# A change to a kernel

A Trainium2 kernel in raw Bass for eight cores. Each change is traced through the code before it is run; then its result is given, and at the end why.

## The inputs

From the reference program:

~~~python
D_MODEL = 1024
BATCH = 1
SEQ = 1024
DEPTH = 1
CHUNK = 64
D_MIX = D_MODEL
D_CONV = D_MIX // 2
CONV_WIDTH = 3
N_HEADS = 8
HEAD_DIM = (D_MIX - D_CONV) // N_HEADS
D_ATTN = N_HEADS * HEAD_DIM
ROT_DIM = HEAD_DIM // 4
ROPE_THETA = 500000.0
IDX_HEADS = 4
IDX_DIM = 64
IDX_ROT_DIM = IDX_DIM // 4
INDEX_TOPK = 256
Q_BLOCK = 128
EPS = 1e-6
SPLIT_SIZES = (
    D_CONV, D_CONV, D_CONV, D_CONV,
    D_ATTN, D_ATTN, D_ATTN, D_ATTN,
    IDX_HEADS * IDX_DIM, IDX_DIM, IDX_HEADS,
)
PROJ_DIM = sum(SPLIT_SIZES)
kernel_name = "hybrid_shortconv_dsa_sandwich"
_drawn_inputs = setup_inputs
def setup_inputs(seed: int = 0) -> dict:
    key = jax.random.key(seed)
    ks = jax.random.split(key, 7)
    x = jax.random.normal(ks[0], (BATCH, SEQ, D_MODEL), jnp.float32)
    norm_pre_g = 1.0 + 0.05 * jax.random.normal(ks[1], (DEPTH, D_MODEL), jnp.float32)
    w_in = jax.random.normal(ks[2], (DEPTH, D_MODEL, PROJ_DIM), jnp.float32) * (D_MODEL ** -0.5)
    conv_w = jax.random.normal(ks[3], (DEPTH, CONV_WIDTH, D_CONV), jnp.float32) * (CONV_WIDTH ** -0.5)
    w_out = jax.random.normal(ks[4], (DEPTH, D_MIX, D_MODEL), jnp.float32) * (D_MIX ** -0.5)
    norm_post_g = 1.0 + 0.05 * jax.random.normal(ks[5], (DEPTH, D_MODEL), jnp.float32)
    return {"x": x, "norm_pre_g": norm_pre_g, "w_in": w_in, "conv_w": conv_w,
            "w_out": w_out, "norm_post_g": norm_post_g}
def setup_inputs(seed=0):
    import zlib
    import numpy as np
    out = dict(_drawn_inputs(seed))
    spreads = {}
    factors = {}
    for name, (base, spread) in spreads.items():
        noise = np.random.default_rng([zlib.crc32(name.encode()), seed]).standard_normal(out[name].shape)
        drawn = base * np.exp(spread * noise) if base else spread * noise
        out[name] = __import__('jax').numpy.asarray(drawn.astype(out[name].dtype))
    for name, factor in factors.items():
        out[name] = (out[name] * factor).astype(out[name].dtype)
    return out
~~~

## The kernel

This version passes the check below. Parts that the changes do not touch are left out, as marked.

~~~python
from contextlib import ExitStack
import numpy as np
import concourse.bass as bass
from concourse import mybir
F32 = mybir.dt.float32
F32R = mybir.dt.float32r
BF16 = mybir.dt.bfloat16
I32 = mybir.dt.int32
I16 = mybir.dt.int16
U16 = mybir.dt.uint16
ALU = mybir.AluOpType
ACT = mybir.ActivationFunctionType
CORES = 8
P = 128
SEQ, DM = 1024, 1024
TILES = SEQ // P
KB = DM // P
HALF = 512
CHUNK = 64
TOPK = 256
HEADS, HD = 8, 64
IH = 4
ROT = 16
RH = ROT // 2
DC = 512
CB = DC // P
TAPS = 3
HALO = TAPS - 1
OWN = P + HALO
IQC = IH * HD + IH
# ... lines 31 to 34 left out
SCALE = HD ** -0.5
IDX_SCALE = (HD ** -0.5) * (IH ** -0.5)
# ... lines 37 to 40 left out
Q_BLOCK, H_BLOCK, C_BLOCK, ZA_BLOCK, ZC_BLOCK, B_BLOCK = range(6)
BLOCK_COL = {"q": 4 * DC, "h": 0, "c": 2 * DC, "zc": 3 * DC, "b": DC, "za": 7 * DC}
Q_UNITS = tuple(range(2, 6))
# ... lines 44 to 67 stand in the diff
LOGITS = [(h, n) for h in range(IH) for n in range(2)]
def build(nc, t_in, out):
    ctx = ExitStack()
    base = [(nc.sbuf_base + 63) // 64 * 64]
    size = {F32: 4, F32R: 4, BF16: 2, I32: 4}
    def place(name, shape, dt, at=None):
        n = (size[dt] * int(np.prod(shape[1:])) + 31) // 32 * 32
        off = base[0] if at is None else at
        if at is None:
            base[0] += n
        assert off + n <= nc.sbuf_usable_end, (name, off, n, nc.sbuf_usable_end)
        return nc.alloc_sbuf_tensor_at(name, shape, dt, offset=off), off, off + n
    def sem(name):
        return ctx.enter_context(nc.semaphore(name))
    with ctx:
        xh, X, _ = place("xh", [P, KB, SEQ], F32R)
        xl, o_xl, x_end = place("xl", [P, KB, SEQ], F32R)
        xraw, _, _ = place("xraw", [P, KB, SEQ], F32, o_xl)
        KH, o_KH, _ = place("KH", [P, PAIRS, SEQ], F32R)
        KL, o_KL, _ = place("KL", [P, PAIRS, SEQ], F32R)
        KS, _, _ = place("KS", [P, PAIRS, SEQ], F32, o_KH)
        Kf, _, _ = place("Kf", [P, PAIRS, SEQ], F32, o_KL)
        sq, _, e = place("sq", [P, 2, SEQ], F32, o_KL)
        diag, _, _ = place("diag", [P, TILES, P], F32, o_KL)
# ... lines 92 to 114 stand in the diff
        sqj, _, _ = place("sqj", [P, DM], F32, o_kd)
        x_first, _, _ = place("x_first", [P, SEQ], F32, o_kd)
        kt, _, _ = place("kt", [P, SEQ], I32, o_kd)
        adm2, _, _ = place("adm2", [P, SEQ], F32, o_kd)
# ... lines 119 to 124 left out
        gp = small("gp", KB)
        taps, _, _ = place("taps", [P, CB, TAPS], F32)
        r2_diag, r2b = small("r2_diag", OWN), small("r2b", OWN)
        cosq, sinq = small("cosq", RH), small("sinq", RH)
        stdT, rstd = small("stdT", TILES), small("rstd", TILES)
# ... lines 130 to 133 left out
        cnt, below, ge, cm, cand = (small(n, 1) for n in ("cnt", "below", "ge", "cm", "cand"))
# ... lines 135 to 137 left out
        r1, r2 = small("r1", HEADS * RH), small("r2", HEADS * RH)
        wi2, _, e = place("wi2", [P, KB, P], F32R, o_V)
        kiraw, _, e = place("kiraw", [P, KB, HD], F32, e)
        iqh, o_iqh, e = place("iqh", [P, KB, IQC], F32R, e)
        iql, o_iql, e = place("iql", [P, KB, IQC], F32R, e)
        sq_third, _, _ = place("sq_third", [P, SEQ], F32, o_iqh)
        squares = (sq[:, 0, :], sq[:, 1, :], sq_third[:])
        iqraw, _, _ = place("iqraw", [P, KB, IQC], F32, o_iql)
        kk, o_kk, e = place("kk", [P, SEQ], F32, e)
        assert e <= o_V + (TILES - 1) * 2 * 4 * DC
        ks, _, _ = place("ks", [P, SEQ], F32, o_KL + (PAIRS - 1) * 4 * SEQ)
        kc, _, _ = place("kc", [P, SEQ], F32, o_kd)
        kiH, _, e = place("kiH", [P, SEQ], F32R, o_V)
        rl, _, e = place("rl", [P, 2, HALF], F32, e)
        adm, _, e = place("adm", [P, SEQ], F32, e)
        qiH, _, e = place("qiH", [P, IH, P], F32R, e)
        qiL, _, e = place("qiL", [P, IH, P], F32R, e)
        iq, _, e = place("iq", [P, (IH + 1) * HD], F32, e)
# ... lines 156 to 169 stand in the diff
        tz, _, e = place("tz", [P, DC], F32, e)
        gz, _, e = place("gz", [P, DC], F32, e)
        ga, _, e = place("ga", [P, DC], F32, e)
        yc, _, e = place("yc", [P, CB, P], F32, e)
        yf, _, e = place("yf", [P, PAIRS, P], F32, e)
        other, _, e = place("other", [P, 2, P], F32, e)
        yTh, _, e = place("yTh", [P, KB, P], F32R, e)
        yTl, _, e = place("yTl", [P, KB, P], F32R, e)
        assert e <= x_end
        oS, _, e = place("oS", [P, DM], F32, o_Pr)
        sqo, _, e = place("sqo", [P, DM], F32, e)
        xr, _, _ = place("xr", [P, DM], F32, o_xo)
        gP, _, _ = place("gP", [P, DM], F32, o_xo + 4 * DM)
        banks = ctx.enter_context(nc.psum_tensor("banks", [P, 8, HALF], F32))
# ... lines 184 to 194 stand in the diff
        x_first_loaded = [sem(f"x_first_loaded{n}") for n in range(2)]
        ki_w_loaded = [sem(f"ki_w_loaded{a}") for a in range(2)]
        iq_w_loaded = [sem(f"iq_w_loaded{a}") for a in range(2)]
# ... lines 198 to 205 stand in the diff
                half, second = divmod(K_UNITS.index(n), 2)
                return (S["k_psum"], 4 * half + 4) if second else (S["k_half"], half + 1)
            if n in V_UNITS:
                return (S["v_unit"], n - V_UNITS[0] + 1) if n < V_UNITS[-1] else (S["v_psum"], TILES)
            if n in OUT_UNITS:
                return S["out_unit"], n - OUT_UNITS[0] + 1
            b, j = next((b, us.index(n)) for b, us in OWN_UNITS.items() if n in us)
            return (S["own_unit"], 3 * b + j + 1) if j < 3 else (S["own_psum"], b + 1)
        def place_of(n):
            return n % RING if n < FIRST_TAIL else TAIL_PLACES[(n - FIRST_TAIL) % len(TAIL_PLACES)]
        def unit_raw(n):
            a = place_of(n)
            return wraw[:, a, :] if a < RING else more_raw[a - RING][:]
        def unit_lo(n):
            a = place_of(n)
            return wlo[:, a, :] if a < RING else more_lo[a - RING][:]
        def unit_hi(n):
# ... lines 223 to 232 stand in the diff
        def _(sp):
            def load_unit(n):
                if place_of(n) >= RING and n < FIRST_TAIL + len(TAIL_PLACES):
                    sp.wait_ge(*((S["bias_ready"], 1) if place_of(n) == RING else (S["k_rope"], 3 * PAIRS)))
                elif n >= RING:
                    sp.wait_ge(*released(max(m for m in range(n) if place_of(m) == place_of(n))))
                sp.dma_start(unit_raw(n), t_in["units"][n]).then_inc(unit_loaded[place_of(n)], 16)
            def load_x(k):
                sp.dma_start(xraw[:, k, :], t_in["xT"][k]).then_inc(x_loaded[k], 16)
            with nc.allow_non_contiguous_dma(reason="small tables"):
                sp.dma_start(x_first[:, 0:HALF], t_in["xT"][0][:, 0:HALF]).then_inc(x_first_loaded[0], 16)
                sp.dma_start(gp[:], t_in["gains"]).then_inc(S["gp_loaded"], 16)
                sp.dma_start(kiraw[:, 0:4, :], t_in["w_ki"][:, 0:4, :]).then_inc(ki_w_loaded[0], 16)
                sp.dma_start(x_first[:, HALF:SEQ], t_in["xT"][0][:, HALF:SEQ]).then_inc(x_first_loaded[1], 16)
                load_unit(0)
                for k in (1, 2, 3):
                    load_x(k)
                sp.dma_start(kiraw[:, 4:8, :], t_in["w_ki"][:, 4:8, :]).then_inc(ki_w_loaded[1], 16)
# ... lines 251 to 257 stand in the diff
                sp.dma_start(halo_row[0:HALO, :], t_in["halo_rows"]).then_inc(S["halo_loaded"], 16)
                for n in range(2, 5):
                    load_unit(n)
                sp.dma_start(rotC[:], t_in["rot"][0]).then_inc(S["tables_loaded"], 16)
                sp.dma_start(rotS[:], t_in["rot"][1]).then_inc(S["tables_loaded"], 16)
                sp.dma_start(cosq[:], t_in["rot_own"][0]).then_inc(S["tables_loaded"], 16)
                sp.dma_start(sinq[:], t_in["rot_own"][1]).then_inc(S["tables_loaded"], 16)
                sp.dma_start(taps[:], t_in["taps"]).then_inc(S["taps_loaded"], 16)
                load_unit(5)
                load_unit(6)
                sp.wait_ge(S["iq_psum"], 1)
# ... lines 269 to 300 left out
        def _(pool):
# ... lines 302 to 308 left out
            g.affine_select(out=ident[:], in_=ident[:], compare_op=ALU.not_equal, fill=1.0, base=0,
                            pattern=[[-1, P]], channel_multiplier=1).then_inc(S["ident_ready"], 1)
# ... lines 311 to 325 stand in the diff
                g.tensor_tensor(KS[:, b, :], KS[:, b, :], rotS[:], ALU.mult).then_inc(S["k_rope"], 1)
# ... lines 327 to 354 stand in the diff
            def three(acc, lh, ll, rh, rl_, first, last):
                mm(acc, lh, rh, start=first, stop=False)
                mm(acc, lh, rl_, start=False, stop=False)
                return mm(acc, ll, rh, start=False, stop=last)
            def k_job(cb, n, k, unit, kk_):
                wh = unit_hi(unit).rearrange("p (k c) -> p k c", k=4)[:, kk_, (cb % 2) * P:(cb % 2 + 1) * P]
                wl = unit_lo(unit).rearrange("p (k c) -> p k c", k=4)[:, kk_, (cb % 2) * P:(cb % 2 + 1) * P]
                cols = slice(n * HALF, (n + 1) * HALF)
                return three(pb[3 + 2 * (cb % 2) + n], wh, wl, xh[:, k, cols], xl[:, k, cols], k == 0, k == KB - 1)
# ... lines 364 to 366 left out
            for k in range(KB):
# ... lines 368 to 375 left out
                for n in range(2):
                    pe.wait_ge(S["x_lo"], 2 * k + n + 1 if k < 2 else k + 3)
                    cols = slice(n * HALF, (n + 1) * HALF)
# ... lines 379 to 386 left out
                for cb in range(2):
                    for n in range(2):
                        i = k_job(cb, n, k, k // 4, k % 4)
                        if k == KB - 1:
                            i.then_inc(S["k_psum"], 1)
                        elif k == 3 and cb == n == 1:
                            i.then_inc(S["k_half"], 1)
            pe.wait_ge(S["diag_ready"], 1)
            for n, b in enumerate((2, 7)):
                mm(pb[b], ones[:], diag[:, 4 * n:4 * n + 4, :].rearrange("p t s -> p (t s)"), start=True, stop=True).then_inc(S["rbc_psum"], 1)
            pe.wait_ge(S["rbc_ready"], 1)
            pe.wait_ge(S["xo_lo"], 1)
            for k in range(KB):
# ... lines 400 to 406 stand in the diff
                pe.wait_ge(*unit_is_split(n))
                hi, lo = unit_hi(n), unit_lo(n)
# ... lines 409 to 426 stand in the diff
                own_unit(Q_BLOCK, j, 7)
            def k_second(k):
                unit = K_UNITS[2 + k // 4]
                if k % 4 == 0:
                    pe.wait_ge(*unit_is_split(unit))
                for cb in (2, 3):
                    for n in range(2):
                        if k == 0:
                            pe.wait_ge(S["k_raw"], 2 * (cb - 2) + n + 1)
# ... lines 436 to 449 left out
            for j, (h, n) in enumerate(LOGITS):
                if j >= 3:
                    pe.wait_ge(S["relu_ready"], j - 2)
                cols = slice(n * HALF, (n + 1) * HALF)
# ... lines 454 to 465 left out
            def v_step(t, k):
# ... lines 467 to 474 left out
                rows = slice(t * P, (t + 1) * P)
# ... lines 476 to 478 left out
                cols = slice((k % 2) * HALF, (k % 2 + 1) * HALF)
                i = three(pb[b], xh[:, k, rows], xl[:, k, rows], unit_hi(n)[:, cols], unit_lo(n)[:, cols], k == 0, k == KB - 1)
                if k == KB - 1:
                    i.then_inc(S["v_psum"], 1)
                elif t == TILES - 1 and k % 2 == 1:
                    i.then_inc(S["v_unit"], 1)
            for t in range(TILES - 2):
                for k in range(KB):
                    v_step(t, k)
            for k in range(KB):
                for t in (TILES - 2, TILES - 1):
                    v_step(t, k)
            for kind, *at in PE_STEPS:
                a = at[0] if at else None
# ... lines 493 to 503 stand in the diff
                        pe.wait_ge(S["gated"], 2)
                    if a in CONV_BANK:
                        conv_unit(a, j)
                    else:
                        own_unit(a, j, 7)
                if kind == "S":
                    b0 = 5 * (a % 2)
                    blk, r = a // 2, HD * (a % 2)
# ... lines 512 to 518 stand in the diff
                    for n in range(2):
                        cols = slice(n * HALF, (n + 1) * HALF)
                        i = three(pb[b0 + n], QTh[r:r + HD, blk, :], QTl[r:r + HD, blk, :], KH[r:r + HD, blk, cols], KL[r:r + HD, blk, cols], True, True)
                    i.then_inc(S["s_psum"], 1)
# ... lines 523 to 529 stand in the diff
                        for jj in range(4):
                            j = 4 * hf + jj
                            i = nc.tensor.transpose(pb[2 + hf][:, jj * P:(jj + 1) * P], Pr[:, a % 2, j * P:(j + 1) * P], ident[:])
                        i.then_inc(S["t_psum"], 1)
                if kind == "O":
                    pe.wait_ge(S["t_lo"], a + 1)
                    if a % 2:
                        pe.wait_ge(S["o_summed"], a)
# ... lines 538 to 544 stand in the diff
                               PT[:, a % 2, j, :, :].rearrange("p s r -> p (s r)"), start=(j == 0), stop=(j == TILES - 1))
                    if a % 2:
                        pe.wait_ge(S["ga_scaled"], a + 1)
                        i = nc.tensor.transpose(pb[4][:, 2 * P:3 * P], ga[:, (a // 2) * P:(a // 2 + 1) * P], ident[:])
                    i.then_inc(S["o_psum"], 1)
                if kind == "Y":
                    pe.wait_ge(S["gated"], 3)
                    for b in range(CB):
                        i = nc.tensor.transpose(pb[7][:, b * P:(b + 1) * P], gz[:, b * P:(b + 1) * P], ident[:])
                    i.then_inc(S["gzT_psum"], 1)
                if kind == "F":
# ... lines 556 to 560 left out
                    for hf in range(2):
                        cols = slice(hf * HALF, (hf + 1) * HALF)
# ... lines 563 to 568 left out
        def _(act):
# ... lines 570 to 578 left out
            for k in range(KB):
                if k == 0:
                    for n in range(2):
                        cols = slice(n * HALF, (n + 1) * HALF)
# ... lines 583 to 589 left out
                if k == 1:
                    act.wait_ge(x_loaded[1], 16)
                    A(squares[1], xraw[:, 1, :], ACT.Square).then_inc(S["squares"], 1)
                    for n in range(2):
                        cols = slice(n * HALF, (n + 1) * HALF)
                        A(xh[:, 1, cols], xraw[:, 1, cols], ACT.Copy, scale=gp[:, 1:2]).then_inc(S["x_hi"], 1)
                    A(squares[0], x_first[:], ACT.Square).then_inc(S["squares"], 1)
                if k >= 2:
                    act.wait_ge(x_loaded[k], 16)
                    A(xh[:, k, :], xraw[:, k, :], ACT.Copy, scale=gp[:, k:k + 1]).then_inc(S["x_hi"], 1)
                    if k >= 3:
                        act.wait_ge(S["sq_step"], max(k - 3, 1))
                    A(squares[k % 3], xraw[:, k, :], ACT.Square).then_inc(S["squares"], 1)
# ... lines 603 to 610 stand in the diff
                A(iqh[:, 4 * a:4 * a + 4, :], iqraw[:, 4 * a:4 * a + 4, :], ACT.Copy).then_inc(S["iqw_hi"], 1)
            for n in (2, 3, 4):
# ... lines 613 to 615 left out
            A(sqj[:], xrow[:], ACT.Square, accum_out=ss[:, 0:1]).then_inc(S["own_squares"], 1)
            act.wait_ge(S["halo_loaded"], 16)
            act.wait_ge(S["own_squares"], 1)
            A(sqj[0:HALO, :], halo_row[0:HALO, :], ACT.Square, accum_out=ss[0:HALO, 1:2]).then_inc(S["own_squares"], 1)
            act.wait_ge(S["own_squares"], 2)
            A(std[:], ss[:], ACT.Sqrt, bias=eps[:], scale=1.0 / DM).then_inc(S["std_ready"], 1)
# ... lines 622 to 637 left out
            for n in range(2):
                cols = slice(n * HALF, (n + 1) * HALF)
# ... lines 640 to 654 left out
            def task(s):
                if s[0] == "H":
                    round_unit(int(s[1:]))
                if s[0] == "K":
                    b = int(s[1:])
                    act.wait_ge(S["k_rope"], 3 * b + 3)
                    A(KH[:, b, :], Kf[:, b, :], ACT.Copy).then_inc(S["k_hi"], 1)
                if s == "B":
                    act.wait_ge(S["r2_psum"], 1)
                    A(r2b[:], pb[7][:, 0:OWN], ACT.Copy).then_inc(S["r2_ready"], 1)
                if s[0] == "Q":
                    act.wait_ge(S["qT_psum"], 1)
                    A(QTh[:].rearrange("p b s -> p (b s)"), pb[7], ACT.Copy).then_inc(S["qT_hi"], 1)
                if s[0] == "V":
                    t = int(s[1:])
# ... lines 670 to 676 stand in the diff
            act.wait_ge(S["key_step"], 11)
            for step in range(2 * BITS + 1):
                for s in TASKS.get(step, ()):
                    task(s)
                if step == BITS:
                    act.wait_ge(S["search_step"], 1)
                    A(kd[:], key[:].bitcast(I16)[:, 1::2], ACT.Identity, bias=need[:], scale=65536.0).then_inc(S["kd_ready"], 1)
                if step < 2 * BITS:
                    low = step >= BITS
                    count(step, key[:, HALF:SEQ] if low else key[:, HALF:SEQ].bitcast(I16)[:, 1::2])
                if step == 2 * BITS - 1:
                    act.wait_ge(S["cand_ready"], 2 * BITS + 2)
                    act.wait_ge(S["below_ready"], 2 * BITS)
                    act.wait_ge(S["sel_step"], 3 * 2 * BITS)
                    A(junk[:], key[:], ACT.Sign, scale=-1.0, bias=cand[:], accum_out=below[:]).then_inc(S["below_ready"], 1)
            for kind, *at in ACT_STEPS:
                a = at[0] if at else None
                if kind == "v":
# ... lines 695 to 706 stand in the diff
                if kind == "tc":
                    act.wait_ge(S["own_psum"], ZC_BLOCK + 1)
                    act.wait_ge(S["gated"], 1)
                    A(tz[:], pb[7], ACT.Tanh, scale=half_rstd[:]).then_inc(S["tz_ready"], 1)
                if kind == "e":
                    act.wait_ge(S["s_masked"], a + 1)
                    A(Pr[:, a % 2, :], Pr[:, a % 2, :], ACT.Exp, bias=nmax[:, a:a + 1], scale=-1.0, accum_out=rsum[:, a:a + 1]).then_inc(S["p_ready"], 1)
                if kind == "t":
                    if a >= 2:
                        act.wait_ge(S["o_psum"], a - 1)
                    act.wait_ge(S["t_psum"], 2 * a + 2)
# ... lines 718 to 724 left out
                if kind == "y":
                    act.wait_ge(S["y_conv"], 1)
                    A(yTh[:, 0:CB, :], yc[:], ACT.Copy).then_inc(S["yc_hi"], 1)
            nc.scalar.preload_act_table(ACT.Sqrt)
            act.wait_ge(S["t_lo"], HEADS)
            act.wait_ge(S["ya_lo"], PAIRS)
            for n in range(2):
                act.wait_ge(S["out_psum"], n + 1)
                A(sqo[:, n * HALF:(n + 1) * HALF], pb[n], ACT.Square, accum_out=sso[:, n:n + 1]).then_inc(S["out_sq"], 1)
            act.wait_ge(S["out_step"], 1)
            A(stdo[:], sso[:, 2:3], ACT.Sqrt, bias=eps[:], scale=1.0 / DM).then_inc(S["out_std"], 1)
            act.wait_ge(S["out_ready"], 2)
            nc.scalar.dma_start(out[:, HALF:DM], oS[:, HALF:DM]).then_inc(S["stored"], 16)
# ... lines 738 to 746 stand in the diff
                v = src.rearrange("p (h d) -> p h d", d=HD)
                x1, x2 = v[:, :, 0:RH], v[:, :, RH:ROT]
                a, b = (r[:, 0:heads * RH].rearrange("p (h d) -> p h d", d=RH) for r in (r1, r2))
                V.tensor_tensor(a, x2, s, ALU.mult).then_inc(st, 1)
                V.tensor_tensor(b, x1, s, ALU.mult).then_inc(st, 1)
                dve.wait_ge(st, 2)
                V.tensor_tensor(x1, x1, c, ALU.mult).then_inc(st, 1)
                V.tensor_tensor(x2, x2, c, ALU.mult).then_inc(st, 1)
                dve.wait_ge(st, 4)
                V.tensor_tensor(x1, x1, a, ALU.subtract).then_inc(st, 1)
# ... lines 757 to 771 left out
                    V.tensor_tensor(wlo[:, 0, 0:FIRST], wraw[:, 0, 0:FIRST], whi[:, 0, 0:FIRST].bitcast(F32), ALU.subtract).then_inc(S["first_lo"], 1)
# ... lines 773 to 781 left out
                    V.tensor_tensor(sqsum[:], squares[0] if k == 1 else sqsum[:], squares[k % 3], ALU.add).then_inc(S["sq_step"], 1)
# ... lines 783 to 793 left out
            V.tensor_tensor(halo_rstd2[:], rstd_own[:, 1:2], rstd_own[:, 1:2], ALU.mult).then_inc(S["own_rstd"], 1)
# ... lines 795 to 800 left out
            for n in range(2):
                dve.wait_ge(S["ki_tmp"], n + 1)
                cols = slice(n * HALF, (n + 1) * HALF)
# ... lines 804 to 807 left out
            V.tensor_tensor(kk[0:HD, :], kk[0:HD, :], rbc[0:HD, :], ALU.mult).then_inc(S["ki_raw"], 1)
            dve.wait_ge(S["ki_raw"], 1)
            def scale_k(j):
                b, n = divmod(j, 2)
                cols = slice(n * HALF, (n + 1) * HALF)
                dve.wait_ge(S["k_psum"], j + 1)
                if j == 0:
                    dve.wait_ge(S["rbc_psum"], 2)
                    dve.wait_ge(S["own_squares"], 2)
                V.tensor_tensor(Kf[:, b, cols], pb[3 + 2 * (b % 2) + n], rbc[:, cols], ALU.mult).then_inc(S["k_raw"], 1)
# ... lines 818 to 823 stand in the diff
                scale_k(j)
            dve.wait_ge(S["tables_loaded"], 64)
            dve.wait_ge(S["ki_swapped"], 32)
            V.tensor_tensor(ks[0:ROT, :], ks[0:ROT, :], rotS[0:ROT, :], ALU.mult).then_inc(S["ki_rope"], 1)
            dve.wait_ge(S["ki_rope"], 2)
            V.tensor_tensor(kk[0:ROT, :], kc[0:ROT, :], ks[0:ROT, :], ALU.add).then_inc(S["ki_rope"], 2)
            dve.wait_ge(S["iq_ready"], 1)
            V.memset(iq[:, IH * HD:(IH + 1) * HD], 0.0)
            rotate(iq[:, 0:IH * HD], IH, S["iq_rope"])
            for n in range(2):
                cols = slice(n * HALF, (n + 1) * HALF)
# ... lines 835 to 840 left out
            V.tensor_scalar(r2_diag[:, HALO:OWN], ident[:], own, own, ALU.mult, ALU.mult).then_inc(S["r2_built"], 1)
            V.tensor_scalar(r2_diag[:, 0:HALO], ident[:, 0:HALO], halo_rstd2[:], None, ALU.mult).then_inc(S["r2_built"], 1)
# ... lines 843 to 856 left out
            V.scalar_tensor_tensor(key[:], key[:], 0.0, adm[:], ALU.add, ALU.min).then_inc(KEY_STEP, 1)
            dve.wait_ge(KEY_STEP, 9)
            V.tensor_scalar(kt[:], key[:].bitcast(I32), 31, 0x7fffffff, ALU.arith_shift_right, ALU.bitwise_and).then_inc(KEY_STEP, 1)
            dve.wait_ge(KEY_STEP, 10)
            V.tensor_tensor(key[:].bitcast(I32), key[:].bitcast(I32), kt[:], ALU.bitwise_xor).then_inc(KEY_STEP, 1)
            dve.wait_ge(KEY_STEP, 11)
            def task(s):
                if s[0] == "R":
# ... lines 865 to 870 stand in the diff
            SM = S["search_step"]
            sm = 0
            V.memset(cand[:], -0.5).then_inc(S["cand_ready"], 1)
            for step in range(2 * BITS + 1):
                for s in TASKS.get(step, ()):
                    task(s)
                if step == BITS:
                    dve.wait_ge(S["cand_ready"], BITS + 1)
                    V.tensor_scalar(need[:], cand[:], -65536.0, None, ALU.mult).then_inc(SM, 1)
# ... lines 880 to 884 left out
                    dve.sem_inc(S["cand_ready"], 1)
# ... lines 886 to 899 left out
                V.scalar_tensor_tensor(cand[:], ge[:], width, cm[:], ALU.mult, ALU.add).then_inc(S["cand_ready"], 1)
# ... lines 901 to 908 left out
            dve.wait_ge(S["below_ready"], 2 * BITS + 1)
            V.tensor_scalar(need[:], mC[:, SEQ - 1:SEQ], below[:], 0.5, ALU.add, ALU.mult).then_inc(st, 1)
            dve.wait_ge(st, at + 3)
            V.scalar_tensor_tensor(mE[:], mC[:], need[:], mE[:], ALU.is_le, ALU.mult).then_inc(st, 1)
            dve.wait_ge(st, at + 4)
            V.scalar_tensor_tensor(mE[:], key[:], cand[:], mE[:], ALU.is_le, ALU.subtract).then_inc(st, 1)
            dve.wait_ge(st, at + 5)
            dve.wait_ge(S["adm2_loaded"], 16)
            V.scalar_tensor_tensor(bias[:], mE[:], -BIG, adm2[:], ALU.mult, ALU.min).then_inc(S["bias_ready"], 1)
# ... lines 918 to 939 stand in the diff
                    for tap, to in ((2, cv), (1, cv1), (0, cv2)):
                        V.tensor_tensor(to[:], u[:, :, tap:tap + P], taps[:, :, tap:tap + 1].to_broadcast((P, CB, P)), ALU.mult).then_inc(CS, 1)
                    dve.wait_ge(CS, 2)
                    V.tensor_tensor(cv[:], cv[:], cv1[:], ALU.add).then_inc(CS, 1)
                    dve.wait_ge(CS, 4)
                    V.tensor_tensor(cv[:], cv[:], cv2[:], ALU.add).then_inc(CS, 1)
                if kind == "ga":
                    dve.wait_ge(S["tz_ready"], 1)
                    V.scalar_tensor_tensor(ga[:], tz[:], 1.0, pb[7], ALU.add, ALU.mult).then_inc(S["gated"], 1)
                    dve.wait_ge(S["gated"], 1)
                    V.tensor_scalar(ga[:], ga[:], half_rstd[:], None, ALU.mult).then_inc(S["ga_ready"], 1)
                if kind == "gz":
                    dve.wait_ge(S["tz_ready"], 2)
                    V.scalar_tensor_tensor(gz[:], tz[:], 1.0, pb[7], ALU.add, ALU.mult).then_inc(S["gated"], 1)
# ... lines 954 to 956 left out
                    V.scalar_tensor_tensor(gz[:], pb[7], half_rstd2[:], gz[:], ALU.mult, ALU.mult).then_inc(S["gated"], 1)
# ... lines 958 to 977 left out
                if kind == "o":
                    rows = slice(HD * (a % 2), HD * (a % 2) + HD)
# ... lines 980 to 994 left out
                    V.tensor_tensor(yc[:].rearrange("p b s -> p (b s)"), pb[7], cv[:].rearrange("p b s -> p (b s)"), ALU.mult).then_inc(S["y_conv"], 1)
# ... lines 996 to 1000 left out
            for n in range(2):
                cols = slice(n * HALF, (n + 1) * HALF)
# ... lines 1003 to 1010 left out
            for n in range(2):
                cols = slice(n * HALF, (n + 1) * HALF)
# ... lines 1013 to 1059 left out
~~~

## The check

Each version is built for the chip and then run in the instruction-level simulator with its race detector on. The run must end, and the outputs must be finite and agree with the reference within bounds. A version can fail by a data race, a semaphore race, a deadlock, NaN or inf, wrong values, a read of memory that it has not written, or a refusal by the build. The simulator fills memory that was never written with NaN and refuses most reads of bytes that still belong to an earlier tile.

## Change 1, to the kernel above

~~~diff
--- before.py
+++ after.py
@@ -44,24 +44,24 @@
 V_UNITS = tuple(range(8, 12))
 OWN_UNITS = {0: Q_UNITS, **{b: tuple(range(8 + 4 * b, 12 + 4 * b)) for b in range(1, 6)}}
 OUT_UNITS = tuple(range(32, 40))
+CONV_UNITS = OWN_UNITS[H_BLOCK] + OWN_UNITS[C_BLOCK]
 RING = 5
 FIRST_TAIL = V_UNITS[-1] + 2
 TAIL_PLACES = (6, 3, 4, 0, 1, 2, 5)
 FIRST = 2 * P
-LO_DVE = {15, 17, 19}
 def steps(text):
     names = [(word.rstrip(".0123456789"), word) for word in text.split()]
     return [(name, *(int(n) for n in word[len(name):].split(".") if n)) for name, word in names]
 SP_STEPS = steps("""w13 w14 w15 w16 w17 w18 w19 w20 w21 w22 w23 w24 w25 w26 w27 w28 w29 w30 w31 w32 w33 w34 w35 w36 w37 xr w38 w39""")
 PE_STEPS = steps("""W1.0 W1.1 W1.2 W1.3 W2.0 W2.1 W2.2 W2.3 S0 W3.0 S1 W3.1 S2 T0 W3.2 W3.3 S3 T1 O0 W4.0 S4 W4.1 O1 W4.2 T2 W4.3 S5
 T3 W5.0 W5.1 T4 O2 W5.2 O3 W5.3 S6 T5 Y S7 O4 T6 F0 O5 F1 T7 F2 O6 F3 O7 F4 F5 F6 F7""")
-ACT_STEPS = steps("""h14 h15 v5 h16 v6 v7 h17 h18 h19 hs h20 h21 h22 h23 hc h24 h25 h26 e0 e1 h27 t0 e2 ta h28 t1 o0 h29 e3 h30 o1
+ACT_STEPS = steps("""v5 v6 v7 h20 h21 h22 h23 h24 h25 h26 e0 e1 h27 t0 e2 ta h28 t1 o0 h29 e3 h30 o1
 h31 t2 h32 tc e4 t3 h33 h34 e5 o2 t4 h35 o3 h36 h37 t5 y e6 o4 h38 t6 e7 o5 t7 h39 o6 o7""")
-DVE_STEPS = steps("""l15 K1 K2 l17 K3 l19 hx u m0 m1 m2 p0 ga r0 r1 r2 m3 p1 o0 r3 cv o1 m4 p2 gz m5 p3 r4 r5 o2 p4 o3 gb m6 yq p5 y
+DVE_STEPS = steps("""v5 v6 v7 hx K1 K2 K3 u m0 m1 m2 p0 ga r0 r1 r2 m3 p1 o0 r3 cv o1 m4 p2 gz m5 p3 r4 r5 o2 p4 o3 gb m6 yq p5 y
 r6 m7 o4 p6 o5 r7 p7 o6 o7""")
-POOL_STEPS = steps("""l13 l14 v5 l16 v6 l18 l20 l21 l22 l23 l24 l25 v7 l26 l27 l28 l29 l30 l31 l32 l33 l34 l35 l36 l37 l38 l39""")
-TASKS = {2: ["Q"], 4: ["H11"], 8: ["R4", "R5"], 9: ["R6", "R7"], 10: ["K0"], 12: ["L0"], 13: ["H12"], 14: ["V0", "B"], 17: ["V1"], 19: ["K1"],
-         21: ["V2"], 23: ["K2"], 25: ["V3"], 28: ["K3"], 29: ["H13"], 30: ["V4"]}
+POOL_UNITS = tuple(range(20, 40))
+TASKS = {2: ["Q"], 4: ["H11"], 8: ["R4", "R5"], 9: ["R6", "R7"], 10: ["K0"], 12: ["L0"], 14: ["V0", "B"], 17: ["V1"], 19: ["K1"],
+         21: ["V2"], 23: ["K2"], 25: ["V3"], 28: ["K3"], 30: ["V4"]}
 V_BANK = (0, 1, 2, 3, 4, 5, 6, 7)
 IDX_BANKS = (0, 1, 2)
 CONV_BANK = {H_BLOCK: 0, C_BLOCK: 4}
@@ -92,23 +92,20 @@
         sqsum, _, e = place("sqsum", [P, SEQ], F32, e)
         xrow, _, e = place("xrow", [P, DM], F32, e)
         VP, o_V, _ = place("VP", [P, TILES, HEADS, 2, HD], F32R)
-        VR, _, _ = place("VR", [P, TILES, HEADS, 2, HD], F32, o_V)
         wlo, o_wlo, _ = place("wlo", [P, RING, 2 * HALF], F32R)
         wraw, _, _ = place("wraw", [P, RING, 2 * HALF], F32, o_wlo)
         whi, _, _ = place("whi", [P, RING, 2 * HALF], F32R)
         ident, _, _ = place("ident", [P, P], F32)
         ones, _, _ = place("ones", [P, P], F32)
-        rbc, _, _ = place("rbc", [P, SEQ], F32)
-        xo, o_xo, _ = place("xo", [P, KB, 2, OWN], F32R)
-        xoh, xol = xo[:, :, 0, :], xo[:, :, 1, :]
-        xo_raw, _, _ = place("xo_raw", [P, KB, 2, OWN], F32, o_xo)
-        xog = xo_raw[:, :, 1, :]
+        rbc, o_rbc, _ = place("rbc", [P, SEQ], F32)
+        bias, _, _ = place("bias", [P, SEQ], BF16, o_rbc)
+        xo, o_xo, _ = place("xo", [P, 2, KB, P], F32R)
+        xoh, xol = xo[:, 0, :, :], xo[:, 1, :, :]
+        xg, _, _ = place("xg", [P, KB, OWN], F32)
         rotC, o_rot, _ = place("rotC", [P, SEQ], F32)
         rotS, _, _ = place("rotS", [P, SEQ], F32)
         QTh, _, _ = place("QTh", [P, PAIRS, P], F32R)
         QTl, _, _ = place("QTl", [P, PAIRS, P], F32R)
-        junk, o_junk, _ = place("junk", [P, SEQ], BF16)
-        bias, _, _ = place("bias", [P, SEQ], BF16, o_junk)
         key, o_key, _ = place("key", [P, SEQ], F32)
         kd, o_kd, _ = place("kd", [P, SEQ], F32)
         halo_row, _, _ = place("halo_row", [P, DM], F32, o_key)
@@ -156,14 +153,13 @@
         last_v = o_V + (TILES - 1) * 2 * 4 * DC
         assert e <= o_kk
         qs, _, _ = place("qs", [P, DC], F32, last_v)
-        mE, _, o_mC = place("mE", [P, SEQ], F32, o_V + (TILES - 2) * 2 * 4 * DC)
+        mE, o_mE, o_mC = place("mE", [P, SEQ], F32, o_V + (TILES - 2) * 2 * 4 * DC)
+        junk, _, _ = place("junk", [P, SEQ], BF16, o_mE)
         mC, _, _ = place("mC", [P, SEQ], F32, o_mC)
         Pr, o_Pr, e = place("Pr", [P, 2, SEQ], F32, X)
         PT, o_PT, e = place("PT", [P, 2, TILES, 2, P], F32R, e)
         hT, _, e = place("hT", [P, CB, OWN], F32, e)
-        h_rest, _, e = place("h_rest", [P, CB, OWN], F32, e)
         u, _, e = place("u", [P, CB, OWN], F32, e)
-        c_rest, _, e = place("c_rest", [P, CB, OWN], F32, e)
         cv, _, e = place("cv", [P, CB, P], F32, e)
         cv1, _, e = place("cv1", [P, CB, P], F32, e)
         cv2, _, e = place("cv2", [P, CB, P], F32, e)
@@ -184,11 +180,11 @@
         pb = [banks[:, b, :] for b in range(8)]
         names = """gp_loaded tables_loaded xo_loaded halo_loaded own_loaded adm_loaded adm2_loaded taps_loaded xr_loaded gP_loaded
             ki_swapped stored consts_ready ident_ready swap_zeroed x_hi x_lo wi_hi wi_lo iqw_hi iqw_lo
-            w_hi w_lo_dve w_lo_pool xog_ready xo_hi xo_lo squares own_squares sq_step first_hi first_lo std_ready rstd_ready own_rstd
+            w_hi w_lo xg_ready xo_hi xo_lo squares own_squares sq_step first_hi first_lo std_ready rstd_ready own_rstd
             sums_psum diag_ready rbc_psum rbc_ready ki_psum ki_tmp ki_sum ki_raw ki_rope ki_hi ki_lo iq_psum iq_ready iq_rope qiT_psum qi_hi qi_lo
             logit_psum relu_ready key_step cand_ready below_ready search_step kd_ready sel_step bias_ready
-            k_half k_psum k_raw k_rope k_hi k_lo own_unit own_psum q_ready q_rope qT_psum qT_hi qT_lo v_psum v_unit v_raw v_hi v_lo
-            r2_built r2_psum r2_ready h_moved h_summed h_ready c_moved c_summed u_ready conv_step tz_ready gated y_conv ga_ready s_psum s_masked p_ready t_psum
+            k_half k_psum k_raw k_rope k_hi k_lo own_unit own_psum q_ready q_rope qT_psum qT_hi qT_lo v_psum v_unit v_hi v_lo
+            r2_built r2_psum r2_ready h_ready u_ready conv_step tz_ready gated y_conv ga_ready s_psum s_masked p_ready t_psum
             t_hi t_lo p_inv ga_scaled o_psum o_other o_step o_summed y_attn gzT_psum yc_hi yc_lo ya_hi ya_lo out_unit out_psum out_sq out_step out_std out_scaled out_ready""".split()
         S = {n: sem(n) for n in names}
         x_loaded = [sem(f"x_loaded{k}") for k in range(KB)]
@@ -198,8 +194,10 @@
         unit_loaded = [sem(f"unit_loaded{a}") for a in range(len(TAIL_PLACES))]
         k_swapped = [sem(f"k_swapped{a}") for a in range(PAIRS)]
         def v_parts(t):
-            raw, split = (v[:, t, :, :, :].rearrange("p (g r) s d -> p g (r s) d", r=2) for v in (VR, VP))
-            return raw[:, :, 1:3, :], split[:, :, 0:4:3, :], split[:, :, 1:3, :]
+            split = VP[:, t, :, :, :].rearrange("p (g r) s d -> p g (r s) d", r=2)
+            return split[:, :, 0:4:3, :], split[:, :, 1:3, :]
+        def v_psum(t):
+            return pb[V_BANK[t]].rearrange("p (g s d) -> p g s d", s=2, d=HD)
         block = ctx.enter_context(nc.Block())
         def released(n):
             if n in K_UNITS:
@@ -223,10 +221,9 @@
             a = place_of(n)
             return whi[:, a, :] if a < RING else more_hi[a - RING][:]
         def unit_is_hi(n):
-            return S["w_hi"], n + 1
+            return S["w_hi"], sum(1 for m in range(n + 1) if m not in CONV_UNITS)
         def unit_is_split(n):
-            on_dve = n in LO_DVE
-            return S["w_lo_dve" if on_dve else "w_lo_pool"], sum(1 for m in range(n + 1) if (m in LO_DVE) == on_dve)
+            return S["w_lo"], sum(1 for m in range(n + 1) if m not in CONV_UNITS)
         def unit_arrived(n):
             return unit_loaded[place_of(n)], 16 * sum(1 for m in range(n + 1) if place_of(m) == place_of(n))
         @block.sync
@@ -251,7 +248,7 @@
                 load_unit(1)
                 for k in (4, 5, 6, 7):
                     load_x(k)
-                sp.dma_start(xog, t_in["own_T"]).then_inc(S["xo_loaded"], 16)
+                sp.dma_start(xg[:], t_in["own_T"]).then_inc(S["xo_loaded"], 16)
                 for a in range(2):
                     sp.dma_start(iqraw[:, 4 * a:4 * a + 4, :], t_in["w_iq"][:, 4 * a:4 * a + 4, :]).then_inc(iq_w_loaded[a], 16)
                 sp.dma_start(xrow[:], t_in["own_rows"]).then_inc(S["own_loaded"], 16)
@@ -311,15 +308,15 @@
             g.memset(KS[:], 0.0).then_inc(S["swap_zeroed"], 1)
             def split_unit(n):
                 pool.wait_ge(*unit_is_hi(n))
-                g.tensor_tensor(unit_lo(n), unit_raw(n), unit_hi(n).bitcast(F32), ALU.subtract).then_inc(S["w_lo_pool"], 1)
+                g.tensor_tensor(unit_lo(n), unit_raw(n), unit_hi(n).bitcast(F32), ALU.subtract).then_inc(S["w_lo"], 1)
             pool.wait_ge(*unit_is_hi(0))
-            g.tensor_tensor(wlo[:, 0, FIRST:], wraw[:, 0, FIRST:], whi[:, 0, FIRST:].bitcast(F32), ALU.subtract).then_inc(S["w_lo_pool"], 1)
+            g.tensor_tensor(wlo[:, 0, FIRST:], wraw[:, 0, FIRST:], whi[:, 0, FIRST:].bitcast(F32), ALU.subtract).then_inc(S["w_lo"], 1)
             split_unit(1)
             pool.wait_ge(S["xo_loaded"], 16)
             pool.wait_ge(S["gp_loaded"], 16)
-            g.tensor_tensor(xog, xog, gp[:].unsqueeze(2).to_broadcast((P, KB, OWN)), ALU.mult).then_inc(S["xog_ready"], 1)
+            g.tensor_tensor(xg[:], xg[:], gp[:].unsqueeze(2).to_broadcast((P, KB, OWN)), ALU.mult).then_inc(S["xg_ready"], 1)
             pool.wait_ge(S["xo_hi"], 1)
-            g.tensor_tensor(xol, xog, xoh.bitcast(F32), ALU.subtract).then_inc(S["xo_lo"], 1)
+            g.tensor_tensor(xol, xg[:, :, HALO:OWN], xoh.bitcast(F32), ALU.subtract).then_inc(S["xo_lo"], 1)
             def rotate_k(b):
                 pool.wait_ge(S["tables_loaded"], 64)
                 pool.wait_ge(k_swapped[b], 64)
@@ -327,28 +324,15 @@
                 g.tensor_tensor(Kf[:, b, :], Kf[:, b, :], rotC[:], ALU.mult).then_inc(S["k_rope"], 1)
                 pool.wait_ge(S["k_rope"], 3 * b + 2)
                 g.tensor_tensor(Kf[:, b, :], Kf[:, b, :], KS[:, b, :], ALU.add).then_inc(S["k_rope"], 1)
-            def split_v(t):
-                raw, hi, lo = v_parts(t)
-                pool.wait_ge(S["v_raw"], t + 1)
-                g.tensor_scalar(hi, raw, 1.0, 1.0, ALU.mult, ALU.mult).then_inc(S["v_hi"], 1)
-                pool.wait_ge(S["v_hi"], t + 1)
-                g.tensor_tensor(lo, raw, hi.bitcast(F32), ALU.subtract).then_inc(S["v_lo"], 1)
             for n in range(2, 11):
                 split_unit(n)
             rotate_k(0)
             split_unit(11)
             rotate_k(1)
             rotate_k(2)
-            split_v(0)
             rotate_k(3)
-            split_unit(12)
-            for t in range(1, 5):
-                split_v(t)
-            for kind, n in POOL_STEPS:
-                if kind == "v":
-                    split_v(n)
-                if kind == "l":
-                    split_unit(n)
+            for n in POOL_UNITS:
+                split_unit(n)
         @block.tensor
         def _(pe):
             mm = nc.tensor.matmul
@@ -400,7 +384,7 @@
                 if k % 4 == 0:
                     pe.wait_ge(S["iqw_lo"], k // 4 + 1)
                 acc = pb[2][:, 0:IQC]
-                i = three(acc, xoh[:, k, HALO:OWN], xol[:, k, HALO:OWN], iqh[:, k, :], iql[:, k, :], k == 0, k == KB - 1)
+                i = three(acc, xoh[:, k, :], xol[:, k, :], iqh[:, k, :], iql[:, k, :], k == 0, k == KB - 1)
             i.then_inc(S["iq_psum"], 1)
             def own_unit(b, j, bank):
                 n = OWN_UNITS[b][j]
@@ -409,18 +393,15 @@
                 for kk_ in range(2):
                     k = 2 * j + kk_
                     cols = slice(kk_ * HALF, (kk_ + 1) * HALF)
-                    i = three(pb[bank], xoh[:, k, HALO:OWN], xol[:, k, HALO:OWN], hi[:, cols], lo[:, cols], k == 0, k == KB - 1)
+                    i = three(pb[bank], xoh[:, k, :], xol[:, k, :], hi[:, cols], lo[:, cols], k == 0, k == KB - 1)
                 i.then_inc(S["own_unit"] if j < 3 else S["own_psum"], 1)
             def conv_unit(b, j):
                 n = OWN_UNITS[b][j]
-                pe.wait_ge(*unit_is_split(n))
+                pe.wait_ge(*unit_arrived(n))
                 for k in (2 * j, 2 * j + 1):
-                    rows = xo[:, k, :, :].rearrange("p s r -> p (s r)")
                     for cb in range(CB):
                         cols = slice((k % 2) * HALF + cb * P, (k % 2) * HALF + (cb + 1) * P)
-                        acc = pb[CONV_BANK[b] + cb][:, 0:2 * OWN]
-                        mm(acc, unit_hi(n)[:, cols], rows, start=(k == 0), stop=False)
-                        i = mm(acc, unit_lo(n)[:, cols], rows, start=False, stop=(k == KB - 1))
+                        i = mm(pb[CONV_BANK[b] + cb][:, 0:OWN], unit_raw(n)[:, cols], xg[:, k, :], start=(k == 0), stop=(k == KB - 1))
                 i.then_inc(S["own_unit"] if j < 3 else S["own_psum"], 1)
             pe.wait_ge(S["rbc_ready"], 2)
             for j in range(4):
@@ -493,11 +474,11 @@
                 if kind == "W":
                     j = at[1]
                     if a == H_BLOCK and j == 0:
-                        pe.wait_ge(S["v_raw"], 4)
+                        pe.wait_ge(S["v_lo"], 4)
                     if a == C_BLOCK and j == 0:
-                        pe.wait_ge(S["v_raw"], TILES)
+                        pe.wait_ge(S["v_lo"], TILES)
                     if a == ZA_BLOCK and j == 0:
-                        pe.wait_ge(S["c_summed"], 1)
+                        pe.wait_ge(S["u_ready"], 1)
                     if a == ZC_BLOCK and j == 0:
                         pe.wait_ge(S["gated"], 1)
                     if a == B_BLOCK and j == 0:
@@ -512,7 +493,7 @@
                     if a == 0:
                         pe.wait_ge(S["qT_lo"], 1)
                     if a < 2:
-                        pe.wait_ge(S["c_summed"] if a else S["h_summed"], 1)
+                        pe.wait_ge(S["u_ready"] if a else S["h_ready"], 1)
                     pe.wait_ge(S["k_lo"], a // 2 + 1)
                     if a >= 2:
                         pe.wait_ge(S["s_masked"], a - 1)
@@ -523,7 +504,7 @@
                 if kind == "T":
                     pe.wait_ge(S["p_ready"], a + 1)
                     if a == 0:
-                        pe.wait_ge(S["h_summed"], 1)
+                        pe.wait_ge(S["h_ready"], 1)
                     for hf in range(2):
                         if a >= 1:
                             pe.wait_ge(S["t_lo"], a)
@@ -538,7 +519,7 @@
                     elif a:
                         pe.wait_ge(S["y_attn"], a // 2)
                     else:
-                        pe.wait_ge(S["c_summed"], 1)
+                        pe.wait_ge(S["u_ready"], 1)
                         pe.wait_ge(S["v_lo"], TILES)
                     for j in range(TILES):
                         i = mm(pb[4][:, 0:2 * P], VP[:, j, a, :, :].rearrange("p s d -> p (s d)"),
@@ -603,8 +584,8 @@
                 if k == 3:
                     round_ki(1)
                     round_unit(1)
-            act.wait_ge(S["xog_ready"], 1)
-            A(xoh, xog, ACT.Copy).then_inc(S["xo_hi"], 1)
+            act.wait_ge(S["xg_ready"], 1)
+            A(xoh, xg[:, :, HALO:OWN], ACT.Copy).then_inc(S["xo_hi"], 1)
             act.wait_ge(S["sq_step"], KB - 3)
             for a in range(2):
                 act.wait_ge(iq_w_loaded[a], 16)
@@ -670,7 +651,7 @@
                     act.wait_ge(S["v_psum"], t + 1)
                     if t >= TILES - 2:
                         act.wait_ge(S["bias_ready"], 1)
-                    A(v_parts(t)[0], pb[V_BANK[t]].rearrange("p (g s d) -> p g s d", s=2, d=HD), ACT.Copy, scale=rstd[:, t:t + 1]).then_inc(S["v_raw"], 1)
+                    A(v_parts(t)[0], v_psum(t), ACT.Copy, scale=rstd[:, t:t + 1]).then_inc(S["v_hi"], 1)
             def count(step, src):
                 act.wait_ge(S["cand_ready"], step + 1 + (step >= BITS))
                 A(junk[:, HALF:SEQ], src, ACT.Sign, scale=-1.0, bias=cand[:], accum_out=below[:]).then_inc(S["below_ready"], 1)
@@ -695,12 +676,6 @@
                     task(f"V{a}")
                 if kind == "h":
                     round_unit(a)
-                if kind == "hs":
-                    act.wait_ge(S["own_psum"], H_BLOCK + 1)
-                    A(h_rest[:], banks[:, 0:CB, OWN:2 * OWN], ACT.Copy).then_inc(S["h_moved"], 1)
-                if kind == "hc":
-                    act.wait_ge(S["own_psum"], C_BLOCK + 1)
-                    A(c_rest[:], banks[:, CB:2 * CB, OWN:2 * OWN], ACT.Copy).then_inc(S["c_moved"], 1)
                 if kind == "ta":
                     act.wait_ge(S["own_psum"], ZA_BLOCK + 1)
                     A(tz[:], pb[7], ACT.Tanh, scale=half_rstd[:]).then_inc(S["tz_ready"], 1)
@@ -738,9 +713,6 @@
         @block.vector
         def _(dve):
             V = nc.vector
-            def rest_of_unit(n):
-                dve.wait_ge(*unit_is_hi(n))
-                V.tensor_tensor(unit_lo(n), unit_raw(n), unit_hi(n).bitcast(F32), ALU.subtract).then_inc(S["w_lo_dve"], 1)
             def rotate(src, heads, st):
                 c = cosq[:].unsqueeze(1).to_broadcast((P, heads, RH))
                 s = sinq[:].unsqueeze(1).to_broadcast((P, heads, RH))
@@ -818,6 +790,12 @@
             def rest_of_k(b):
                 dve.wait_ge(S["k_hi"], b + 1)
                 V.tensor_tensor(KL[:, b, :], Kf[:, b, :], KH[:, b, :].bitcast(F32), ALU.subtract).then_inc(S["k_lo"], 1)
+            def rest_of_v(t):
+                hi, lo = v_parts(t)
+                dve.wait_ge(S["v_hi"], t + 1)
+                for s in range(2):
+                    i = V.scalar_tensor_tensor(lo[:, :, s, :], v_psum(t)[:, :, s, :], rstd[:, t:t + 1], hi[:, :, s, :].bitcast(F32), ALU.mult, ALU.subtract)
+                i.then_inc(S["v_lo"], 1)
             dve.wait_ge(S["own_squares"], 2)
             V.tensor_tensor(kc[0:ROT, :], kk[0:ROT, :], rotC[0:ROT, :], ALU.mult).then_inc(S["ki_rope"], 1)
             for j in range(4):
@@ -865,6 +843,8 @@
                     scale_k(int(s[1:]))
                 if s[0] == "L":
                     rest_of_k(int(s[1:]))
+                if s[0] == "V":
+                    rest_of_v(int(s[1:]))
                 if s[0] == "Q":
                     dve.wait_ge(S["qT_hi"], 1)
                     V.tensor_tensor(QTl[:].rearrange("p b s -> p (b s)"), pb[7], QTh[:].bitcast(F32).rearrange("p b s -> p (b s)"), ALU.subtract).then_inc(S["qT_lo"], 1)
@@ -918,22 +898,18 @@
             CS = S["conv_step"]
             for kind, *at in DVE_STEPS:
                 a = at[0] if at else None
-                if kind == "l":
-                    rest_of_unit(a)
                 if kind == "K":
                     rest_of_k(a)
+                if kind == "v":
+                    rest_of_v(a)
                 if kind == "hx":
-                    dve.wait_ge(S["h_moved"], 1)
-                    V.tensor_tensor(hT[:], banks[:, 0:CB, 0:OWN], h_rest[:], ALU.add).then_inc(S["h_summed"], 1)
-                    dve.wait_ge(S["h_summed"], 1)
+                    dve.wait_ge(S["own_psum"], H_BLOCK + 1)
                     dve.wait_ge(S["r2_ready"], 1)
-                    V.tensor_tensor(hT[:], hT[:], r2b[:].unsqueeze(1).to_broadcast((P, CB, OWN)), ALU.mult).then_inc(S["h_ready"], 1)
+                    V.tensor_tensor(hT[:], banks[:, 0:CB, 0:OWN], r2b[:].unsqueeze(1).to_broadcast((P, CB, OWN)), ALU.mult).then_inc(S["h_ready"], 1)
                 if kind == "u":
-                    dve.wait_ge(S["c_moved"], 1)
-                    V.tensor_tensor(u[:], banks[:, CB:2 * CB, 0:OWN], c_rest[:], ALU.add).then_inc(S["c_summed"], 1)
-                    dve.wait_ge(S["c_summed"], 1)
+                    dve.wait_ge(S["own_psum"], C_BLOCK + 1)
                     dve.wait_ge(S["h_ready"], 1)
-                    V.tensor_tensor(u[:], u[:], hT[:], ALU.mult).then_inc(S["u_ready"], 1)
+                    V.tensor_tensor(u[:], banks[:, CB:2 * CB, 0:OWN], hT[:], ALU.mult).then_inc(S["u_ready"], 1)
                 if kind == "cv":
                     dve.wait_ge(S["taps_loaded"], 16)
                     dve.wait_ge(S["u_ready"], 1)
~~~

### Trace

1. The diff, in order.
- Constants: `CONV_UNITS` (H and C blocks), `LO_DVE` removed, step lists shortened, `H12`/`H13` dropped from `TASKS`, DVE steps gain `v5 v6 v7`.
- Placement: `VR` removed; `bias` moves onto `rbc`; `xo` becomes `[P, 2, KB, P]`; new `xg`; `junk` moves from its own space onto `mE`; `h_rest`, `c_rest` removed.
- Semaphores: one `w_lo`; `xg_ready`; `v_raw`, `h_moved`, `h_summed`, `c_moved`, `c_summed` removed.
- `v_parts` returns hi and lo; `v_psum(t)` names the bank view.
- `unit_is_hi`/`unit_is_split` count units outside `CONV_UNITS`.
- SP loads `own_T` into `xg`; Pool scales it, splits columns `HALO:OWN`, loses `split_v`.
- PE: conv units multiply raw fp32 weights by `xg`; waits move to `v_lo`, `h_ready`, `u_ready`.
- ACT writes V hi from PSUM; DVE writes V lo from PSUM; `hx` and `u` read the banks directly.

2. Unit counts. K takes 0, 1 and (from `Q_UNITS` 2..5 and `V_UNITS` 8..11) 6, 7; conv is 12..19. For n=0 the count is 1, for n=11 it is 12, for n=20 it is 13, for n=39 it is 32. Pool increments `w_lo` for 0, 1, 2..10, 11, then 20..39: the same order and total. ACT rounds 11 in task `H11`, then `h20`..`h39`, with no conv unit between. The counts agree.

3. Raw conv weights. Can Pool or ACT overwrite `unit_raw(n)`, which shares bytes with `unit_lo(n)`? Neither step list names 12..19 now. PE waits `unit_arrived(n)`: for unit 16 (place 0) the units at place 0 up to it are 0, 5, 10, 16, so 64. The place sequence from 13 is 6, 3, 4, 0, 1, 2, 5, then 20 is at 6. Loading 20 waits `released(13)`, which is `own_unit` 3*1+1+1 = 5, given by W1.1. The last tail trip in the conv set, 19, is at place 5 and waits `bias_ready`. No overwrite is seen.

4. Conv matmul operands. `unit_raw(n)[:, cols]` is F32 `[128,128]`; `xg[:, k, :]` is F32 `[128,130]`; output is 130 columns of bank `CONV_BANK[b] + cb`, one group per bank, `start` at k=0 and `stop` at k=7. `xg` was scaled at `xg_ready`, and PE already waited `xo_lo`, which follows it through ACT's `xo_hi`. fp32 products replace a split pair, so precision does not fall, and columns 130..259 have no reader left.

5. `xo` size: 2*8*128*4 = 8192 bytes; `xr` and `gP` at `o_xo` and `o_xo + 4096` fill exactly 8192. Growth overall is 4160 for `xg`, less 128 and 2048: 1984 bytes. The limit and total cannot be formed from the printed lines.

6. V path. For t=0: ACT waits `v_psum` 1, writes hi, `v_hi` 1; DVE task `V0` at step 14 waits `v_hi` 1 and reads the same bank, so ACT and DVE do not read one bank together for that t. Each DVE instruction has one PSUM tensor, a pointer scalar in SBUF and an SBUF input; the lo slots 1:3 and hi slots 0, 3 are disjoint. The increment sits on the second of two; the VectorE queue is strict FIFO. Middle trip t=4 is at step 30 on both engines. Last trip t=7: ACT `v7`, DVE `v7`, both after `bias_ready`.

7. Could this lock? PE's first H unit waits `v_lo` 4, given in steps 14..25. First C unit waits `v_lo` 8, needing ACT `v5 v6 v7` (first in its list) and DVE `v5 v6 v7` (first in its list). `hx` then waits `own_psum` 2, `u` waits 3; PE reaches both before S0 waits `h_ready`. T0 into banks 2, 3 also waits `h_ready`; ZA at bank 7 and S1 at 5, 6 wait `u_ready`. No cycle appears.

8. `bias` on `rbc`. The printed readers of `rbc` are `scale_k` and the `kk` scaling, both DVE. The last, R7, is at step 9; `bias` is written after the whole search by the same engine, with many semaphore round trips between. Any reader in the left-out lines cannot be judged. What is printed keeps them apart.

9. `junk` on `mE`. `mE` starts at `o_V + 6*4096`, 4096 bytes; `junk` is 2048 bytes at the same start. First an older tenant: `kk` starts at 4096+2048+8320+8320 = 22784 from `o_V` and ends at 26880, so `junk` (24576..26624) overlaps it. `kk` feeds the key indexes and logits; ACT's `count` starts after `key_step` 11, past those. V tile 6 is written only after `bias_ready`. Those two close.

10. The question left: are ACT's last write to `junk` and DVE's writes to `mE` ordered? ACT issues at step 2*BITS-1 `A(junk[:], key[:], ACT.Sign, ... accum_out=below[:])` after waits on `cand_ready` 2*BITS+2, `below_ready` 2*BITS and `sel_step` 6*BITS. All are met by the end of the search steps; none concerns `mE`. `cand_ready` starts at 1 from the memset, gains one per step and one `sem_inc` at BITS, so 2*BITS+2 is just the final `cand`.

11. On DVE, `dve.wait_ge(S["below_ready"], 2 * BITS + 1)` is followed at once by `need` from `mC[:, SEQ - 1:SEQ]`, then `mE = (mC <= need) * mE`. That instruction reads `mE`, so its first contents, and `mC`, were written before that wait, in lines 901 to 908, left out. The step numbers say so too: `need` brings `st` to `at + 3`, leaving two earlier increments for such writes. Both depend on the final `cand`, as ACT's Sign does, and the wait that covers the Sign comes after them.

12. So after the final `cand`, ACT writes 2048 bytes at `mE` while DVE writes the same bytes, and may read them for the running count in `mC`. Before the change `junk` had its own space, and its only other tenant, `bias`, was written after the `below_ready` 2*BITS+1 wait; that order does not extend to `mE`. The engines have separate streams, and only semaphores order them. A wait for the same count hidden in 901 to 908 would make the printed one redundant.

13. Weighing. Unit counts, conv matmuls, V split and bank reuse hold. The fault met first is an unordered write pair, ACT `junk[:]` against DVE `mE`, at the end of the search; it can also spoil the tie mask, but the race detector should meet the overlap first. Remaining doubt lies in the unseen 901 to 908 and in the space total. The forecast is a data race.

Verdict before the run: it fails with a data race (chance of passing: 10 in 100).

### Result

The version failed with a data race.

~~~text
RaceCondition: Single-core race (core 0)
WRITE(junk_135) without proper synchronization with prior op WRITE(mE_134) which is DVE instruction #216, but this WRITE is only synchronized with DVE instructions through #215.
Prior Instruction I-2234 : DVE TensorScalarPtr wait:S[cand_ready]>=34 out=[dt.float32@mE_134_set:[[1024, 128], [1, 1024]]] in=[dt.float32@key_74_set:[[1024, 128], [1, 1024]], dt.float32@cand_108_set:[[1, 128], [1, 1]]] op0=AluOpType.is_equal reverse0=False op1=AluOpType.bypass reverse1=False apply_transpose=False is_tensor_scalar_addr=False is_scalar_tensor_tensor=False is_tensor_tensor_scan=False negate_second_output=False  update:S[sel_step]++1
Current Instruction I-1658 : ACT Activation wait:S[sel_step]>=96 out=[dt.bfloat16@junk_135_set:[[1024, 128], [1, 1024]], dt.float32@below_105_set:[[1, 128], [1, 1]]] in=[dt.float32@key_74_set:[[1024, 128], [1, 1024]], dt.float32@cand_108_set:[[1, 128], [1, 1]], -1, 0] func=ActivationFunctionType.Sign  update:S[below_ready]++1
~~~

## Trying a fix

Step 12 found it: ACT's last Sign writes junk_135 after waiting for sel_step 96 and cand_ready 34, while DVE #216, the is_equal into mE_134, needs only cand_ready 34. DVE must wait for below_ready 33 before that write, directly after the final cand.

~~~diff
--- before.py
+++ after.py
@@ -879,4 +879,6 @@
                 dve.wait_ge(st, 3 * step + 3)
                 V.scalar_tensor_tensor(cand[:], ge[:], width, cm[:], ALU.mult, ALU.add).then_inc(S["cand_ready"], 1)
+                if step == 2 * BITS - 1:
+                    dve.wait_ge(S["below_ready"], 2 * BITS + 1)
             last = S["cand_ready"], 2 * BITS + 2
             at = 3 * 2 * BITS
~~~

The final cand brings cand_ready to 34; the Sign needs that, below_ready 32 and sel_step 96, all given by DVE instructions up to #215, so the new wait should not lock. Every mE write then follows the Sign, and junk stays on mE with no space added. The remaining risk is a second fault hidden behind this one: bias on rbc, the conv banks, or the late V tiles. Passing is more likely than not. Chance of passing: 77 in 100.

The patched version passed the check.

The run confirms that the wait closes the race and that no second fault stops the check; the patched version was not run on a chip. The line of the first `mE` write is left out of the listing, so its place after the new wait rests on the message, which names it as the DVE instruction that waits for `cand_ready` 34, and on the passing run. The patch cures the fault and keeps the whole change, but gives up the overlap of the Sign with DVE's first `mE` write. Giving `junk` its own 2048 bytes would also do, space permitting. The forecast's "all given by DVE instructions up to #215" is false for `below_ready`: ACT's Sign instructions increment it.

## Why change 1 failed

In the kernel before, the same Sign line was safe because `junk` shared bytes only with `bias`, which DVE writes after its `below_ready` wait. The deciding rule comes from the message and the overview page of the Trainium skill: engines run in parallel and only semaphores order them. A chip would be exposed too (not run): if ACT's bytes land after DVE's, the first half of `mE` holds signs when the tie mask is formed.

The trace in hindsight. Steps 10 to 12 decided it, and they hold. The recounts hold: `cand_ready` 1 + 32 + 1 = 34, `sel_step` 96, `junk` at 24576..26624 from `o_V`, unit counts 13 and 32, growth 1984 bytes. Step 11 inferred the first write of `mE` from left-out lines; the message confirms it as I-2234. The space total left open in step 5 is settled, since the build went through. The doubt in step 8 about unseen readers of `rbc` is settled as far as the simulator by the pass of the patched version, which keeps `bias` on those bytes. No second fault was named.

To carry over. When a discard buffer is moved onto another tensor's bytes, take its last write, including a final one outside the regular count, and find the wait that orders it against the new tenant's first write. A wait placed after that first write does not cover it.
